# A change to a kernel

A Trainium2 kernel in raw Bass. Each change is traced through the code before it is run; then its result is given, and at the end why.

## The inputs

From the reference program:

~~~python
D_MODEL = 1024
BATCH = 1
SEQ = 512
DEPTH = 2
GRID_W = 64
CTX_LEN = 256
N_MIXERS = 4
MIX_DIFF, MIX_GMLP, MIX_NATTEN, MIX_FOURIER = 0, 1, 2, 3
CTX_READERS = (MIX_DIFF, MIX_NATTEN)
EPS = 1e-6
NEG_INF = -1e30
ROPE_BASE = 10000.0
DA_HEADS = 8
DA_HEAD_DIM = 64
DA_V_DIM = 2 * DA_HEAD_DIM
DA_WIDTH = DA_HEADS * DA_V_DIM
DA_Q_BLOCK = 128
GM_CHUNK = 128
GM_GROUPS = 8
GM_WIDTH = 2 * D_MODEL
GM_GROUP_DIM = GM_WIDTH // GM_GROUPS
NA_HEADS = 16
NA_HEAD_DIM = D_MODEL // NA_HEADS
NA_WIDTH = NA_HEADS * NA_HEAD_DIM
NA_WIN_R = 8
NA_WIN_C = 16
NA_COL_BLOCK = 16
NA_COL_BAND = 2 * NA_COL_BLOCK
FN_GROUPS = 4
N_EXPERTS = 16
EXPERT_DIM = D_MODEL
EC_CAPACITY_FACTOR = 2
kernel_name = 'hybrid_diffusion_trunk'
_drawn_inputs = setup_inputs
def setup_inputs(seed: int = 0) -> dict:
    key = jax.random.key(seed)
    keys = iter(jax.random.split(key, 40))
    def nrm(shape, scale):
        return jax.random.normal(next(keys), shape, jnp.float32) * scale
    def gain(shape):
        return 1.0 + nrm(shape, 0.02)
    n_a, n_b, n_c, n_d = [len(range(kind, DEPTH, N_MIXERS)) for kind in range(N_MIXERS)]
    d = D_MODEL
    return {
        'x': nrm((BATCH, SEQ, d), 1.0),
        'c': nrm((BATCH, d), 1.0),
        'ctx': nrm((BATCH, CTX_LEN, d), 1.0),
        'c_ctx': nrm((d,), 1.0),
        'ada_w': nrm((DEPTH, d, 6 * d), 0.5 * d ** -0.5),
        'ada_b': nrm((DEPTH, 6 * d), 0.01),
        'mixer_norm_g': gain((DEPTH, d)),
        'moe_norm_g': gain((DEPTH, d)),
        'router_w': nrm((DEPTH, d, N_EXPERTS), d ** -0.5),
        'moe_w_gate': nrm((DEPTH, N_EXPERTS, d, EXPERT_DIM), d ** -0.5),
        'moe_w_up': nrm((DEPTH, N_EXPERTS, d, EXPERT_DIM), d ** -0.5),
        'moe_w_down': nrm((DEPTH, N_EXPERTS, EXPERT_DIM, d), EXPERT_DIM ** -0.5),
        'da_w_in': nrm((n_a, d, 3 * DA_WIDTH), d ** -0.5),
        'da_lambda_q1': nrm((n_a, DA_HEAD_DIM), 0.1),
        'da_lambda_k1': nrm((n_a, DA_HEAD_DIM), 0.1),
        'da_lambda_q2': nrm((n_a, DA_HEAD_DIM), 0.1),
        'da_lambda_k2': nrm((n_a, DA_HEAD_DIM), 0.1),
        'da_subln_g': gain((n_a, DA_V_DIM)),
        'da_w_out': nrm((n_a, DA_WIDTH, d), DA_WIDTH ** -0.5),
        'gm_w_in': nrm((n_b, d, 2 * GM_WIDTH), d ** -0.5),
        'gm_v_g': gain((n_b, GM_WIDTH)),
        'gm_w_s': nrm((n_b, GM_GROUPS, GM_CHUNK, GM_CHUNK), GM_CHUNK ** -0.5),
        'gm_b_s': 1.0 + nrm((n_b, GM_GROUPS, GM_CHUNK), 0.02),
        'gm_w_out': nrm((n_b, GM_WIDTH, d), GM_WIDTH ** -0.5),
        'na_w_in': nrm((n_c, d, 3 * NA_WIDTH), d ** -0.5),
        'na_rpb': nrm((n_c, NA_HEADS, 2 * NA_WIN_R - 1, 2 * NA_WIN_C - 1), 0.1),
        'na_w_out': nrm((n_c, NA_WIDTH, d), NA_WIDTH ** -0.5),
        'fn_w_out': nrm((n_d, d, d), d ** -0.5),
        'final_norm_g': gain((d,)),
    }
def setup_inputs(seed=0):
    import zlib
    import numpy as np
    out = dict(_drawn_inputs(seed))
    spreads = {}
    factors = {'ada_b': 3.028,
     'mixer_norm_g': 6.823,
     'moe_norm_g': 6.159,
     'da_lambda_q1': 6.556,
     'da_lambda_k1': 8.0,
     'da_lambda_q2': 6.363,
     'da_lambda_k2': 8.0,
     'da_subln_g': 8.0,
     'gm_v_g': 8.0,
     'gm_b_s': 8.0,
     'final_norm_g': 2.719}
    for name, (base, spread) in spreads.items():
        noise = np.random.default_rng([zlib.crc32(name.encode()), seed]).standard_normal(out[name].shape)
        drawn = base * np.exp(spread * noise) if base else spread * noise
        out[name] = jnp.asarray(drawn.astype(out[name].dtype))
    for name, factor in factors.items():
        out[name] = (out[name] * factor).astype(out[name].dtype)
    return out
~~~

## The kernel

This version passes the check below. Parts that the changes do not touch are left out, as marked.

~~~python
from contextlib import ExitStack
import numpy as np
import concourse.bass as bass
from concourse import mybir
F32 = mybir.dt.float32
F32R = mybir.dt.float32r
BF16 = mybir.dt.bfloat16
I32 = mybir.dt.int32
ALU = mybir.AluOpType
ACT = mybir.ActivationFunctionType
AX = mybir.AxisListType
P = 128
D = 1024
DT = D // P
SEQ = 512
TT = SEQ // P
CTX = 256
CT = CTX // P
KEYS = CTX + SEQ
# ... lines 20 to 22 left out
HEADS = 8
HD = 64
LAM_INIT = 0.2
SUB_SCALE = 1.0 - LAM_INIT
GW = 2048
GROUPS = 8
NE = 16
CAP = 64
KB = 1024
R_C, R_CC, R_MIX, R_MOE, R_FIN, R_SUB, R_VG, R_N = 0, 8, 16, 32, 48, 56, 57, 73
def rope_tables():
# ... lines 34 to 37 left out
    cos, sin = np.zeros((P, SEQ), np.float32), np.zeros((P, SEQ), np.float32)
    for p in range(P):
        r = p % HD
        ang = ((rows if r < 32 else cols) * inv[r % 16]).astype(np.float32)
        cos[p] = np.cos(ang)
        sin[p] = np.sin(ang) * (-1.0 if r % 32 < 16 else 1.0)
    return cos, sin
def shape_constants():
    cos, sin = rope_tables()
# ... lines 47 to 53 stand in the diff
        return nc.alloc_sbuf_tensor_at(name, shape, dt, offset=base + int(kb * KB))
    cursor = [16 * KB]
    def small(name, shape, dt=F32):
        a = nc.alloc_sbuf_tensor_at(name, shape, dt, offset=base + cursor[0])
        size = int(np.prod(shape[1:])) * (2 if dt == BF16 else 4)
        cursor[0] += (size + 31) // 32 * 32
        assert cursor[0] <= 26 * KB
        return a
    def sem(name):
        return ctx.enter_context(nc.semaphore(name))
    XT = at("XT", 0, [P, DT, SEQ])
    ident = small("ident", [P, P])
# ... lines 66 to 71 stand in the diff
    CT2 = small("CT2", [P, 96])
    silu_c = small("silu_c", [P, DT, 32])
    MOD = small("MOD", [P, 2, 48])
    MODC = small("MODC", [P, 16])
    coef = small("coef", [P, 5, DT])
    rw = small("rw", [P, 2, DT, NE])
    lam4 = at("lam4", 120, [P, 4, HD])
    shift_rw = small("shift_rw", [P, DT, NE])
    const_lg = small("const_lg", [P, NE])
# ... lines 81 to 84 left out
    ny = small("ny", [P, HEADS * TT])
# ... lines 86 to 91 left out
    AFF = small("AFF", [P, TT, NE])
    PM = small("PM", [P, TT, NE])
    MB = small("MB", [P, TT, NE], BF16)
    LG = small("LG", [P, TT, NE])
    st4 = small("st4", [P, 2, TT])
    aff_c = small("aff_c", [P, 2])
    vsq = small("vsq", [P, TT, 4])
    XR = at("XR", 58, [P, TT, D])
    CR = at("CR", 74, [P, CT, D])
# ... lines 101 to 120 left out
    COS = at("COS", 198, [P, SEQ])
    SIN = at("SIN", 200, [P, SEQ])
    QT = at("QT", 202, [P, KEYS])
# ... lines 124 to 130 left out
    E = [at(f"E{i}", 162 + 6 * i, [P, 2, KEYS]) for i in range(4)]
# ... lines 132 to 134 left out
    DGA = [at("DGA0", 42, [P, TT, P]), at("DGA1", 44, [P, TT, P])]
    OHh = at("OHh", 122, [P, HEADS, SEQ], F32R)
    OHl = at("OHl", 138, [P, HEADS, SEQ], F32R)
    rawo = [at(f"rawo_{i}", (50, 54, 186, 190, 194, 198, 202, 186)[i], [P, 2, 512]) for i in range(8)]
    stoh = [at(f"stoh_{i}", 154 + 8 * i, [P, 2, 512], F32R) for i in range(2)]
# ... lines 140 to 155 stand in the diff
    HIDT = at("HIDT", 186, [P, TT, P])
    YS = at("YS", 188, [P, D])
    YH = at("YH", 192, [P, D], F32R)
    YL = at("YL", 196, [P, D], F32R)
    H1h = at("H1h", 26, [P, DT, SEQ], F32R)
    H1l = at("H1l", 42, [P, DT, SEQ], F32R)
# ... lines 162 to 182 stand in the diff
    bank = [ctx.enter_context(nc.psum_tensor(f"bank{i}", [P, 512], F32)) for i in range(2)]
    sc_a = ctx.enter_context(nc.psum_tensor("sc_a", [P, 1536], F32))
    sc_b = ctx.enter_context(nc.psum_tensor("sc_b", [P, 1536], F32))
    SCP = [sc_a, sc_b]
    PB = [bank[0][:, :], bank[1][:, :]] + [s[:, 512 * i:512 * i + 512] for s in SCP for i in range(3)]
    s_small = sem("small_loads_landed")
    s_xload = sem("x_landed")
    s_cload = sem("ctx_landed")
# ... lines 191 to 216 left out
    nx, nc_, nm0, ng, nm1 = Norm(0, 0), Norm(1, 1), Norm(2, 2), Norm(3, 2), Norm(4, 3)
# ... lines 218 to 222 left out
    s_evv = sem("v_sums_copied")
    s_shuf = sem("rope_halves_swapped")
# ... lines 225 to 231 stand in the diff
        if not isinstance(n, int) or n > 0:
            eng.wait_ge(s, n)
    class Chain:
        def __init__(self, eng, s):
            self.eng, self.s, self.n = eng, s, 0
        def link(self, ins):
            ins.then_inc(self.s, 1)
            self.n = self.n + 1
            self.eng.wait_ge(self.s, self.n)
# ... lines 241 to 247 left out
    for r0, name in ((R_C, "c"), (R_CC, "c_ctx"), (R_MIX, "mixer_norm_g"), (R_MOE, "moe_norm_g"), (R_FIN, "final_norm_g"),
                     (R_SUB, "da_subln_g"), (R_VG, "gm_v_g")):
        src = t[name] if len(t[name].shape) == 1 else t[name].rearrange("a n -> (a n)")
        rows = src.rearrange("(r p) -> r p", p=P)
# ... lines 252 to 258 stand in the diff
                    for i, name in enumerate(("da_lambda_q1", "da_lambda_k1", "da_lambda_q2", "da_lambda_k2"))]
    SMALL = 16 * len(SMALL_LOADS)
    def three(out_, wh, wl, xh, xl, first, last, **kw):
        nc.tensor.matmul(out_, wh, xh, start=first, stop=False, **kw)
        nc.tensor.matmul(out_, wh, xl, start=False, stop=False, **kw)
        return nc.tensor.matmul(out_, wl, xh, start=False, stop=last, **kw)
    def pe_sums(pe, N, sq, acc, tokens):
# ... lines 266 to 271 left out
        mm.then_inc(N["sums"], 1)
# ... lines 273 to 276 left out
    def rsqrt(ch, sums, n, scale):
        v, y, a = nv[:, 0:n], ny[:, 0:n], na[:, 0:n]
        ch.link(nc.vector.tensor_scalar(v, sums, scale, EPS, ALU.mult, ALU.add))
        ch.link(nc.vector.tensor_scalar(y.bitcast(I32), v.bitcast(I32), 1, None, ALU.logical_shift_right))
        ch.link(nc.vector.tensor_scalar(y.bitcast(I32), y.bitcast(I32), -1.0, float(0x5F3759DF), ALU.mult, ALU.add))
        for _ in range(3):
            ch.link(nc.vector.tensor_tensor(a, y, y, ALU.mult))
            ch.link(nc.vector.scalar_tensor_tensor(a, a, -0.5, v, ALU.mult, ALU.mult))
            ch.link(nc.vector.scalar_tensor_tensor(y, a, 1.5, y, ALU.add, ALU.mult))
    def diagonal(dg, n, done):
        for i in range(n):
            ins = nc.vector.tensor_scalar(dg[:, i, :], ident[:, :], ny[:, i:i + 1], None, ALU.mult)
        ins.then_inc(done, 1)
    def act_squares(act, N, src, sq, tokens, ready=None):
        for d in range(DT):
            if ready is not None:
                act.wait_ge(ready[0], ready[1](d))
            nc.scalar.activation(sq[:, d, 0:tokens], src[:, d, 0:tokens], ACT.Square).then_inc(N["squares"], 1)
    def sp_projections(sp):
        sp.dma_start(XR[:, :, :], t["x"][0].rearrange("(a p) n -> p a n", p=P)).then_inc(s_xload, 16)
        sp.dma_start(CR[:, :, :], t["ctx"][0].rearrange("(a p) n -> p a n", p=P)).then_inc(s_cload, 16)
        def first_sweep(layer, m, used):
            if m + used >= RA:
                sp.wait_ge(s_ada, m + used - RA + 1)
# ... lines 301 to 306 stand in the diff
            for step in range(2):
                for kind, m, half in STEP:
                    if kind == "w":
                        k = step * 6 + m * 2 + half
                        sp.wait_ge(s_lo, body * 12 + (k + 1))
                        src = t["da_w_in"][0, half * 512:half * 512 + 512, :].rearrange("(a p) n -> p a n", p=P)
                        sp.dma_start(raww[k % RW_][:, :, :], src[:, :, bass.ds(body * 512 + (m * D + step * 256), 256)]
                                     ).then_inc(s_wland[k % RW_], 16)
                    else:
                        k = step * 16 + m
                        sp.wait_ge(s_ada, body * 32 + (HEAD_PIECES + k - RA + 1))
                        kt, c0 = m // 2, (step + 1) * 2048 + m % 2 * 1024
                        src = t["ada_w"][bass.ds(body, 1), kt * P:(kt + 1) * P, c0:c0 + 1024]
                        sp.dma_start(rawa[k % RA][:, :], src.rearrange("a p n -> p (a n)")).then_inc(
# ... lines 321 to 417 left out
        for dst, src in SMALL_LOADS:
# ... lines 419 to 438 left out
        def hi(body, k):
            act.wait_ge(s_wland[k % RW_], body * 64 + (k // RW_ + 1) * 16)
            act.wait_ge(s_pw, body * 12 + (k + 1))
            nc.scalar.activation(st0h[k % 2][:, :, :], raww[k % RW_][:, :, :], ACT.Copy).then_inc(s_hi, 1)
# ... lines 443 to 463 left out
        src = PB[7].rearrange("p (b g r) -> p g b r", b=4, g=4)[:, :, :, r]
# ... lines 465 to 490 left out
        for N, src, u, b in ((nx, XT, U0, 0), (nc_, CXT, UC0, 3)):
# ... lines 492 to 512 left out
    def dve_projections(dve):
        with dve.Fori(0, 2) as body:
            for step in range(2):
                for r in range(4):
# ... lines 517 to 532 left out
                    nc.vector.tensor_tensor(dst, dst, RT[:, :], ALU.add).then_inc(s_rope, 1)
# ... lines 534 to 542 left out
    def pool_head(pool):
        nc.gpsimd.memset(ones[:, :], 1.0).then_inc(s_const, 1)
        nc.gpsimd.memset(silu_c[:, :, :], 0.0).then_inc(s_const, 1)
        nc.gpsimd.memset(ones_b[:, 0:32], 1.0).then_inc(s_lo, RW_)
# ... lines 547 to 553 stand in the diff
        def lo(body, k):
            pool.wait_ge(s_hi, body * 12 + (k + 1))
            nc.gpsimd.tensor_tensor(st0l[k % 2][:, :, :], raww[k % RW_][:, :, :], st0h[k % 2][:, :, :],
                                    ALU.subtract).then_inc(s_lo, 1)
# ... lines 558 to 746 left out
        def lo(head, count, b):
            q = QF[:, head, :].rearrange("p a n -> p (a n)")
            k = KF[:, head, :].rearrange("p a n -> p (a n)")
            for n, (dst, src, hi) in enumerate(((Ql[b][0:HD, 0, :], q[0:HD, :], Qh[b][0:HD, 0, :]),
                                                (Ql[b][HD:P, 1, :], q[HD:P, :], Qh[b][HD:P, 1, :]),
                                                (Kl[b][:, :], k, Kh[b][:, :]))):
                pool.wait_ge(s_qkh, count + (n + 1))
                if n > 0:
                    pool.wait_ge(s_qkl, count + n)
                nc.gpsimd.tensor_tensor(dst, src, hi, ALU.subtract).then_inc(s_qkl, 1)
            pool.wait_ge(s_qkl, count + 3)
# ... lines 758 to 778 left out
    s_xo = sem("attention_added_to_stream")
# ... lines 780 to 825 left out
        def hi(n):
            split_piece(act, n, rawo[n][:, :, :], stoh[n % 2][:, :, :], (s_oland[n], 16), s_opw, s_ohi)
# ... lines 828 to 841 left out
    def dve_out_projection(dve, ch):
# ... lines 843 to 860 left out
        for h in range(HEADS):
# ... lines 862 to 867 left out
            nc.vector.tensor_tensor(OHl[:, h, :], OF[:, h, :], OHh[:, h, :], ALU.subtract).then_inc(s_ohl, 1)
        dve_router_weights(ch, 0)
        dve_add_to_stream(dve, s_opw, 0, 16, (4, 0), s_xo)
    def dve_add_to_stream(dve, used, layer, gate, banks, done):
        for d in range(DT):
# ... lines 873 to 875 left out
            nc.vector.scalar_tensor_tensor(XT[:, d, :], PB[banks[d // 4] + d % 4], g, XT[:, d, :], ALU.mult,
                                           ALU.add).then_inc(done, 1)
    PAIRS = NE // 2
# ... lines 879 to 889 stand in the diff
            used=("expert_piece_used", PAIRS * PIECES), sg=("silu_ready", NE), hid=("hidden_ready", NE),
            hidm=("hidden_turned", NE), hidt=("hidden_by_feature_ready", NE), ys=("outputs_scaled", 2 * NE),
            yh=("outputs_hi_ready", PAIRS), yl=("outputs_lo_ready", PAIRS), sc=("outputs_scattered", PAIRS * DT),
            acc=("outputs_added", (PAIRS - 1) * DT), add=("experts_added_to_stream", DT))
# ... lines 894 to 910 left out
    def sp_moe(sp, L, before):
        S = ME[L]
        def load(i, r):
            name = ("moe_w_gate", "moe_w_up", "moe_w_down")[r % 6 // 2]
            src = t[name][L, bass.ds(i * 2 + r // 6, 1), r % 2 * 512:r % 2 * 512 + 512, :]
            sp.dma_start(RING[L][r % WR][:, :, :], src.rearrange("e (a p) n -> p (e a) n", p=P)).then_inc(
# ... lines 917 to 923 left out
        with sp.Fori(1, PAIRS) as i:
            for r in range(PIECES):
# ... lines 926 to 985 stand in the diff
        for d in range(DT):
            if d == 0:
                pe.wait_ge(*S("afc", i))
            if d >= 2:
                if isinstance(i, int) and i == PAIRS:
                    pe.wait_ge(*S("add", d - 1))
# ... lines 992 to 996 left out
    def pe_moe(pe, L):
        S = ME[L]
        def pair(i, first, last):
            for a in range(2):
                for m in range(3):
                    if m == 2:
                        if a == 0:
# ... lines 1004 to 1010 stand in the diff
                                pe.wait_ge(*S("acc", i * DT))
                            for e in range(2):
# ... lines 1013 to 1019 stand in the diff
                            mm.then_inc(S["afm"], 1)
                            pe.wait_ge(*S("sm", i + 1))
                        elif not last:
                            pe.wait_ge(*S("oh", i + 2))
# ... lines 1024 to 1052 left out
        over_pairs(pe, pair)
        pe_scatter(pe, S, PAIRS)
# ... lines 1055 to 1073 stand in the diff
        act.wait_ge(*S("gath", count))
        for d in range(4):
            ins = nc.scalar.activation(XS[:, d, :], PB[4][:, d * P:d * P + P], ACT.Identity,
                                       bias=MOD[:, L, 24 + d:25 + d], scale=coef[:, 2 + 2 * L, d:d + 1])
        ins.then_inc(S["xsa"], 1)
    def act_moe(act, L):
        S = ME[L]
        def pair(i, first, last):
            for a in range(2):
# ... lines 1083 to 1106 left out
                for half in range(2):
                    rows = slice(half * 64, half * 64 + 64)
                    nc.scalar.activation(YS[a * 64:a * 64 + 64, half * 512:half * 512 + 512], PB[2][rows, :], ACT.Copy,
                                         scale=aff_c[rows, a:a + 1]).then_inc(S["ys"], 1)
# ... lines 1111 to 1113 left out
            nc.scalar.activation(YH[:, :], YS[:, :], ACT.Copy).then_inc(S["yh"], 1)
        over_pairs(act, pair)
    def dve_one_hots(S, e):
        for j in range(TT):
            for a in range(2):
                ins = nc.vector.tensor_scalar(OH[:, j, a * CAP:a * CAP + CAP], slots[:, :], PM[:, j, e(a)], None,
                                              ALU.is_equal)
        ins.then_inc(S["oh"], 1)
    def dve_router_weights(ch, L):
        S = ME[L]
        n = 2 + 2 * L
        dve_coef(ch, n, MOD[:, L, 32:40], CT1[:, R_MOE + 8 * L:R_MOE + 8 * L + 8])
# ... lines 1126 to 1143 stand in the diff
        dve.wait_ge(*S("soft", 1))
        for i in range(TT):
            ins = nc.vector.tensor_scalar(LG[:, i, :], LG[:, i, :], st4[:, 0, i:i + 1], None, ALU.subtract)
        ins.then_inc(S["soft"], 1)
        nc.vector.tensor_copy(na[:, 0:TT], ny[:, 0:TT]).then_inc(S["fac"], 1)
        dve.wait_ge(*S("soft", 3))
        ch.link(nc.vector.tensor_reduce(st4[:, 1, :], LG[:, :, :], AX.X, ALU.add))
        ch.link(nc.vector.reciprocal(st4[:, 0, :], st4[:, 1, :]))
# ... lines 1152 to 1179 stand in the diff
        dve_gathered(dve, L, 1)
    def dve_gathered(dve, L, count):
        S = ME[L]
        dve.wait_ge(*S("gath", count))
        for d in range(4, DT):
            ins = nc.vector.tensor_scalar(XS[:, d, :], PB[5][:, (d - 4) * P:(d - 3) * P], coef[:, 2 + 2 * L, d:d + 1],
                                          MOD[:, L, 24 + d:25 + d], ALU.mult, ALU.add)
        ins.then_inc(S["xsb"], 1)
    def dve_moe(dve, L):
        S = ME[L]
        dve.wait_ge(*S("zero", 1))
        def add(i):
# ... lines 1192 to 1196 left out
        def pair(i, first, last):
# ... lines 1198 to 1218 left out
            nc.vector.tensor_tensor(YL[:, :], YS[:, :], YH[:, :], ALU.subtract).then_inc(S["yl"], 1)
        over_pairs(dve, pair)
        for d in range(DT):
            dve.wait_ge(*S("sc", (PAIRS - 1) * DT + d + 1))
            nc.vector.scalar_tensor_tensor(XT[:, d, :], PB[6 + d % 2], MOD[:, L, 40 + d:41 + d], XT[:, d, :], ALU.mult,
                                           ALU.add).then_inc(S["add"], 1)
    V_PIECES = U_PIECES = GW // 512 * (DT // 2)
    O_PIECES = D // 512 * (GW // P // 2)
    s_gland = [sem(f"gmlp_w_landed_{i}") for i in range(RAWG)]
    s_ghi = sem("gmlp_w_hi_ready")
# ... lines 1229 to 1242 stand in the diff
    s_gh = sem("gated_hi_ready")
    s_gl = sem("gated_lo_ready")
    s_xg = sem("gmlp_added_to_stream")
    V_AHEAD = 8
    def sp_gmlp(sp):
        sp.wait_ge(*ME[0]("used", PAIRS * PIECES))
# ... lines 1249 to 1251 left out
        sp.wait_ge(*ME[0]("sc", PAIRS * DT))
        sp.wait_ge(*ME[0]("yl", PAIRS))
        for n in range(V_PIECES + U_PIECES + O_PIECES):
            if n >= RAWG:
                sp.wait_ge(s_glo, n - RAWG + 1)
            if n < V_PIECES + U_PIECES:
                c = GW + n // 4 * 512 if n < V_PIECES else (n - V_PIECES) // 4 * 512
                src = t["gm_w_in"][0, n % 4 * 256:n % 4 * 256 + 256, c:c + 512]
# ... lines 1260 to 1269 left out
    def pe_gmlp(pe):
        pe_sums(pe, ng, SQ1, PB[0], SEQ)
        pe.wait_ge(*ng("diag", 1))
# ... lines 1273 to 1278 left out
        with pe.Fori(0, 2) as body:
            for c in range(2):
                for n in range(4):
                    pe.wait_ge(s_glo, body * 8 + (c * 4 + n + 1))
                    for j in range(2):
                        kt = 2 * n + j
# ... lines 1285 to 1291 stand in the diff
                    mm.then_inc(s_gused, 1)
        for c in range(4):
            for n in range(4):
                pe.wait_ge(s_glo, V_PIECES + c * 4 + n + 1)
                for j in range(2):
                    kt = 2 * n + j
# ... lines 1298 to 1304 stand in the diff
                        mm = three(PB[m], stgh[n % 2][:, j, w], stgl[n % 2][:, j, w], H1h[:, kt, :], H1l[:, kt, :],
                                   kt == 0, kt == DT - 1)
                mm.then_inc(s_gused, 1)
# ... lines 1308 to 1321 stand in the diff
            pe.wait_ge(s_glo, V_PIECES + U_PIECES + n + 1)
            for j in range(2):
                kt = 2 * kp + j
                if chunk == 0:
                    pe.wait_ge(s_gl, kt + 1)
                for m in range(4):
                    if kt == 0:
                        if chunk == 0:
                            pe.wait_ge(s_ut, 12 + m + 1)
# ... lines 1331 to 1340 stand in the diff
            split_piece(act, n, rawg[n % RAWG][:, :, :], stgh[n % 2][:, :, :], (s_gland[n % RAWG], (n // RAWG + 1) * 16),
                        s_gused, s_ghi)
# ... lines 1343 to 1345 left out
        for d in range(DT):
            act.wait_ge(*ng("scaled", d + 1))
            nc.scalar.activation(H1h[:, d, :], U1[:, d, :], ACT.Identity, bias=MOD[:, 1, d:d + 1]).then_inc(ng["hi"], 1)
        act.wait_ge(s_ws, 1)
        for i in range(2):
            src = PB[2 + i].rearrange("p (a n) -> p a n", a=4)
# ... lines 1352 to 1364 stand in the diff
                act.wait_ge(s_gt, 2 * (4 * (c - 1) + m) + 2)
            nc.scalar.activation(UT[:, m, :], PB[m], ACT.Gelu_apprx_tanh).then_inc(s_ut, 1)
        for n in range(2, V_PIECES + U_PIECES + O_PIECES):
            c = n // 4 - 1
            if 0 <= c < 4 and n % 4 in (1, 2):
                for i in range(2):
                    v_tile(c, 2 * (n % 4 - 1) + i)
# ... lines 1372 to 1383 stand in the diff
        dve.wait_ge(*ng("sums", 1))
        rsqrt(ch, PB[0][:, 0:TT], TT, 1.0 / D)
        diagonal(DG1, TT, ng["diag"])
        dve.wait_ge(*ng("spread", 1))
        dve.wait_ge(*ME[0]("add", DT))
        for d in range(DT + 1):
            if d < DT:
                nc.vector.scalar_tensor_tensor(U1[:, d, :], XT[:, d, :], coef[:, 3, d:d + 1], PB[1], ALU.mult,
                                               ALU.mult).then_inc(ng["scaled"], 1)
            if d > 0:
# ... lines 1394 to 1415 stand in the diff
            if f >= 2:
                dve.wait_ge(s_gl, f - 1)
            for i in range(TT):
                tok = slice(i * P, i * P + P)
                ins = nc.vector.scalar_tensor_tensor(buf[:, tok], PB[4 + f % 4][:, tok], CT1[:, R_VG + f:R_VG + f + 1],
                                                     BSB[:, f // 2, :], ALU.mult, ALU.add)
            ins.then_inc(s_gt, 1)
            dve.wait_ge(s_gt, 2 * f + 1)
# ... lines 1424 to 1433 stand in the diff
                dve.wait_ge(s_gused, V_PIECES + U_PIECES + 8 * (d // 4 + 1))
            nc.vector.scalar_tensor_tensor(XT[:, d, :], PB[d], MOD[:, 1, 16 + d:17 + d], XT[:, d, :], ALU.mult,
                                           ALU.add).then_inc(s_xg, 1)
# ... lines 1437 to 1544 left out
        ch = Chain(dve, s_dve)
# ... lines 1546 to 1578 left out
        dtype = _mybir.dt.from_np(a.dtype)
# ... lines 1580 to 1583 left out
~~~

## The check

Each version is built for the chip and then run in the instruction-level simulator with its race detector on. The run must end, and the outputs must be finite and agree with the reference within bounds. A version can fail by a data race, a semaphore race, a deadlock, NaN or inf, wrong values, a read of memory that it has not written, or a refusal by the build. The simulator fills memory that was never written with NaN and refuses most reads of bytes that still belong to an earlier tile.

## Change 1, to the kernel above

~~~diff
--- before.py
+++ after.py
@@ -47,7 +47,8 @@
     ident = np.eye(P, dtype=np.float32)
     tri = np.triu(np.ones((P, P), np.float32))
     slots = np.broadcast_to(np.arange(1, CAP + 1, dtype=np.float32), (P, CAP))
-    return np.ascontiguousarray(np.concatenate([cos, sin, ident, tri, slots], axis=1))
+    select = np.tile(np.eye(32, dtype=np.float32), (4, 1))
+    return np.ascontiguousarray(np.concatenate([cos, sin, ident, tri, slots, select], axis=1))
 def build(nc, ctx, t, out):
     base = 16512
     def at(name, kb, shape, dt=F32):
@@ -66,6 +67,7 @@
     ident_r = small("ident_r", [P, P], F32R)
     ones = small("ones", [P, P])
     slots = small("slots", [P, CAP])
+    select = small("select", [P, 32])
     tri = small("tri", [P, P], BF16)
     ones_b = small("ones_b", [P, P], BF16)
     CT1 = small("CT1", [P, R_N])
@@ -140,16 +142,17 @@
     stol = [at(f"stol_{i}", 158 + 8 * i, [P, 2, 512], F32R) for i in range(2)]
     WR = 6
     ring = [at(f"ring_{i}", 26 + 16 * i, [P, 4, D]) for i in range(WR)]
-    HHt = at("HHt", 122, [P, TT, D], F32R)
-    HLt = at("HLt", 138, [P, TT, D], F32R)
+    XTM = at("XTM", 122, [P, TT, D])
     ACC = at("ACC", 154, [P, DT, SEQ])
     SQ = at("SQ", 170, [P, DT, SEQ])
-    DG = at("DG", 186, [P, TT, P])
+    SUMC = at("SUMC", 186, [P, SEQ])
+    LOGC = at("LOGC", 188, [P, SEQ])
+    rw_pad = at("rw_pad", 206, [P, DT, 32])
     WK = at("WK", 200, [NE, SEQ])
     MKT = at("MKT", 202, [NE, SEQ])
     M8 = at("M8", 204, [NE, 8])
     XS = at("XS", 170, [P, DT, P])
-    OH = at("OH", 178, [P, TT, P], F32R)
+    OH = at("OH", 178, [P, TT, P])
     SM = at("SM", 180, [P, SEQ], F32R)
     SG = at("SG", 182, [P, SEQ])
     HID = at("HID", 184, [P, SEQ])
@@ -162,21 +165,20 @@
     U1 = at("U1", 58, [P, DT, SEQ])
     SQ1 = at("SQ1", 74, [P, DT, SEQ])
     DG1 = at("DG1", 94, [P, TT, P])
-    RWh = at("RWh", 58, [P, TT, D], F32R)
-    RWl = at("RWl", 74, [P, TT, D], F32R)
+    RW1 = at("RW1", 58, [P, TT, D])
     WSR = at("WSR", 90, [P, GROUPS, P])
     UT = at("UT", 90, [P, 4, SEQ])
     WST = at("WST", 98, [P, GROUPS, P])
     BSB = at("BSB", 102, [P, GROUPS, P])
     stgh = [at(f"stgh_{i}", 106 + 8 * i, [P, 2, 512], F32R) for i in range(2)]
     stgl = [at(f"stgl_{i}", 110 + 8 * i, [P, 2, 512], F32R) for i in range(2)]
-    VH = at("VH", 122, [P, 16, TT, P], F32R)
-    VL = at("VL", 154, [P, 16, TT, P], F32R)
+    V1 = at("V1", 122, [P, 16, TT, P])
+    GH = at("GH", 122, [P, 16, SEQ], F32R)
+    GL = at("GL", 154, [P, 16, SEQ], F32R)
     RAWG = 4
     rawg = [at(f"rawg_{i}", 186 + 4 * i, [P, 2, 512]) for i in range(RAWG)]
     VT = at("VT", 202, [P, 512])
     GT = at("GT", 204, [P, 512])
-    SQV = at("SQV", 94, [P, 512])
     FG = at("FG", 26, [P, DT, SEQ])
     FO = at("FO", 42, [P, TT, D])
     FSQ = at("FSQ", 58, [P, DT, SEQ])
@@ -225,7 +227,7 @@
     s_sin = sem("rope_sine_applied")
     s_cos = sem("rope_cosine_applied")
     s_rope = sem("rope_done")
-    s_vl = sem("v_lo_ready")
+    s_gel = sem("v_activated")
     s_lam = sem("lambda_exponentials_ready")
     s_lamr = sem("lambda_sums_ready")
     def need(eng, s, n):
@@ -252,7 +254,7 @@
         SMALL_LOADS.append((ROWS1[r0:r0 + rows.shape[0], :], rows))
     SMALL_LOADS.append((ROWS2[:, :], t["ada_b"].rearrange("a n -> (a n)").rearrange("(r p) -> r p", p=P)))
     SMALL_LOADS += [(ident[:, :], t["shape_constants"][:, 1024:1152]), (TRI0[:, :], t["shape_constants"][:, 1152:1280]),
-                    (slots[:, :], t["shape_constants"][:, 1280:1344]), (COS[:, :], t["shape_constants"][:, 0:512]),
+                    (slots[:, :], t["shape_constants"][:, 1280:1344]), (select[:, :], t["shape_constants"][:, 1344:1376]), (COS[:, :], t["shape_constants"][:, 0:512]),
                     (SIN[:, :], t["shape_constants"][:, 512:1024])]
     SMALL_LOADS += [(rw[:, i, :, :], t["router_w"][i].rearrange("(a p) n -> p a n", p=P)) for i in range(2)]
     SMALL_LOADS += [(lam4[:, i, :], t[name].partition_broadcast(P).rearrange("p a n -> p (a n)"))
@@ -301,6 +303,7 @@
             c0 = m % 2 * 1024
             sp.dma_start(rawa[m % RA][:, :], t["ada_w"][layer, m // 2 * P:m // 2 * P + P, c0:c0 + 1024]).then_inc(
                 s_aland[m % RA], 16)
+        sp.wait_ge(s_cload, 16)
         for m in range(16):
             first_sweep(0, m, 0)
         with sp.Fori(0, 2) as body:
@@ -547,7 +550,7 @@
         nc.gpsimd.memset(ones_b[:, 32:64], 1.0).then_inc(s_pw, 2)
         nc.gpsimd.memset(ones_b[:, 64:96], 1.0).then_inc(s_evv, 3)
         nc.gpsimd.memset(ones_b[:, 96:112], 1.0).then_inc(s_evk, 2)
-        nc.gpsimd.memset(ones_b[:, 112:120], 1.0).then_inc(s_vl, 8)
+        nc.gpsimd.memset(ones_b[:, 112:120], 1.0).then_inc(s_gel, 8)
         nc.gpsimd.memset(ones_b[:, 120:124], 1.0).then_inc(s_shuf, 1)
         nc.gpsimd.memset(ones_b[:, 124:128], 1.0).then_inc(s_rope, 1)
     def pool_projections(pool):
@@ -879,11 +882,11 @@
     PIECES = 12
     class Signals:
         KINDS = dict(
-            rwc=("router_weights_ready", 2), fac=("token_factors_ready", 1), soft=("router_softmax_chain", 3), aff=("affinities_ready", 1),
+            rwc=("router_weights_ready", 3), fac=("token_factors_ready", 1), soft=("router_softmax_chain", 3), aff=("affinities_ready", 1),
             afft=("affinities_turned", 1), wk=("affinities_by_expert", 1), mask=("chosen_ready", 1),
             maskt=("chosen_turned", 1), mb=("chosen_in_bf16", 1), rank=("ranks_summed", 1),
-            hb=("token_blocks_turned", 2 * TT), hh=("token_blocks_hi_ready", 2 * TT),
-            hl=("token_blocks_lo_ready", 2 * TT), zero=("sums_zeroed", 1), oh=("one_hots_ready", PAIRS),
+            hb=("token_blocks_turned", 2 * TT), tm=("token_blocks_ready", 2 * TT), parts=("row_parts_summed", 1),
+            pc0=("square_sums_copied", 1), pc1=("logit_parts_copied", 1), zero=("sums_zeroed", 1), oh=("one_hots_ready", PAIRS),
             smt=("one_hots_turned", PAIRS), sm=("one_hots_by_slot_ready", PAIRS), afm=("slot_affinities_summed", PAIRS),
             afc=("slot_affinities_ready", PAIRS), gath=("tokens_gathered", PAIRS),
             xsa=("gathered_first_half_copied", PAIRS), xsb=("gathered_second_half_copied", PAIRS),
@@ -926,60 +929,66 @@
                 sp.wait_ge(*S("used", i * PIECES + (r - WR + 1)))
                 load(i, r)
     FREE = [(4, 5, 6, 7, 0, 1, 2, 3), (0, 1, 2, 3, 4, 5, 6, 7)]
-    LG0 = 16
-    CONST0 = LG0 + TT * NE
+    CONST0 = TT * NE
+    SUM0 = CONST0 + NE
+    BLOCK = (2, 3, 4, 0)
     def pe_moe_head(pe, L, N, added):
         S, F = ME[L], FREE[L]
-        sums = PB[F[0]]
-        pe.wait_ge(*S("rwc", 2))
+        pe.wait_ge(*S("rwc", 3))
         for d in range(DT):
+            pe.wait_ge(added, max(d, 1) + 1)
+            g, h = d % 4 * 32, (d + 2) % 4 * 32
+            nc.tensor.matmul(PB[F[1]][g:g + 32, :], rw_pad[:, d, :], XT[:, d, :], start=(d < 4), stop=(d >= 4))
             pe.wait_ge(*N("squares", d + 1))
-            for i in range(TT):
-                nc.tensor.matmul(sums[:, i:i + 1], SQ[:, d, i * P:i * P + P], ones[:, 0:1], start=(d == 0 and i == 0),
-                                 stop=(d == DT - 1), skip_group_check=True)
-            for i in range(TT):
-                nc.tensor.matmul(sums[:, LG0 + i * NE:LG0 + i * NE + NE], XT[:, d, i * P:i * P + P],
-                                 rw[:, L, d, :], start=False, stop=(d == DT - 1), skip_group_check=True)
-            mm = nc.tensor.matmul(sums[:, CONST0:CONST0 + NE], ones[:, :], shift_rw[:, d, :], start=False,
-                                  stop=(d == DT - 1), skip_group_check=True)
+            mm = nc.tensor.matmul(PB[F[0]][h:h + 32, :], ones[:, 0:32], SQ[:, d, :], start=(d < 4), stop=(d >= 4))
+        mm.then_inc(S["parts"], 1)
+        small = PB[F[5]]
+        nc.tensor.matmul(small[:, CONST0:CONST0 + NE], ones[:, :], const_lg[:, :], start=True, stop=True,
+                         skip_group_check=True)
+        pe.wait_ge(*S("pc0", 1))
+        for i in range(TT):
+            nc.tensor.matmul(small[:, SUM0 + i:SUM0 + i + 1], SUMC[:, i * P:i * P + P], select[:, 0:1], start=False,
+                             stop=True, skip_group_check=True)
+        pe.wait_ge(*S("pc1", 1))
+        for i in range(TT):
+            mm = nc.tensor.matmul(small[:, i * NE:i * NE + NE], LOGC[:, i * P:i * P + P], select[:, 0:NE],
+                                  start=False, stop=True, skip_group_check=True)
         mm.then_inc(N["sums"], 1)
         def tokens(n):
             i, half = n % TT, n // TT
-            pe.wait_ge(added, half * 4 + 4 + (n == 3))
             if n >= 4:
-                pe.wait_ge(*S("hl", n - 3))
+                pe.wait_ge(*S("tm", n - 3))
             for j in range(4):
-                mm = nc.tensor.transpose(PB[F[1 + n % 4]][:, j * P:j * P + P], XT[:, half * 4 + j, i * P:i * P + P],
-                                         ident[:, :])
+                mm = nc.tensor.transpose(PB[F[BLOCK[n % 4]]][:, j * P:j * P + P],
+                                         XT[:, half * 4 + j, i * P:i * P + P], ident[:, :])
             mm.then_inc(S["hb"], 1)
         for n in range(4):
             tokens(n)
         pe.wait_ge(*S("aff", 1))
         for i in range(TT):
-            mm = nc.tensor.transpose(PB[F[5]][0:NE, i * P:i * P + P], AFF[:, i, :], ident[:, :])
+            mm = nc.tensor.transpose(PB[F[6]][0:NE, i * P:i * P + P], AFF[:, i, :], ident[:, :])
         mm.then_inc(S["afft"], 1)
         for n in range(4, 8):
             tokens(n)
         pe.wait_ge(*S("mask", 1))
         for i in range(TT):
-            mm = nc.tensor.transpose(PB[F[6]][:, i * NE:i * NE + NE], MKT[:, i * P:i * P + P], ident[0:NE, 0:NE])
+            mm = nc.tensor.transpose(PB[F[7]][:, i * NE:i * NE + NE], MKT[:, i * P:i * P + P], ident[0:NE, 0:NE])
         mm.then_inc(S["maskt"], 1)
         pe.wait_ge(*S("mb", 1))
         for i in range(TT):
             for j in range(i + 1):
-                mm = nc.tensor.matmul(PB[F[7]][:, i * NE:i * NE + NE], tri[:, :] if j == i else ones_b[:, :],
+                mm = nc.tensor.matmul(PB[F[5]][:, i * NE:i * NE + NE], tri[:, :] if j == i else ones_b[:, :],
                                       MB[:, j, :], start=(i == 0), stop=(j == i), skip_group_check=True)
         mm.then_inc(S["rank"], 1)
         pe.wait_ge(*S("oh", 1))
-        pe.wait_ge(*S("hl", 2 * TT))
+        pe.wait_ge(*S("tm", 2 * TT))
         pe_gather(S)
     def pe_gather(S):
         for d in range(DT):
-            for p, part in enumerate((HHt, HLt)):
-                for j in range(TT):
-                    mm = nc.tensor.matmul(PB[4 + d // 4][:, d % 4 * P:d % 4 * P + P], part[:, j, d * P:d * P + P],
-                                          OH[:, j, :], start=(d % 4 == 0 and p == 0 and j == 0),
-                                          stop=(p == 1 and j == TT - 1), skip_group_check=True)
+            for j in range(TT):
+                mm = nc.tensor.matmul(PB[4 + d // 4][:, d % 4 * P:d % 4 * P + P], XTM[:, j, d * P:d * P + P],
+                                      OH[:, j, :], start=(d % 4 == 0 and j == 0), stop=(j == TT - 1),
+                                      skip_group_check=True)
         mm.then_inc(S["gath"], 1)
     def pe_scatter(pe, S, i):
         pe.wait_ge(*S("yl", i))
@@ -1004,7 +1013,7 @@
                             if not first:
                                 pe_scatter(pe, S, i)
                             for j in range(TT):
-                                mm = nc.tensor.transpose(PB[3][:, j * P:j * P + P], OH[:, j, :].bitcast(F32),
+                                mm = nc.tensor.transpose(PB[3][:, j * P:j * P + P], OH[:, j, :],
                                                          ident[:, :])
                             mm.then_inc(S["smt"], 1)
                             if not first:
@@ -1013,7 +1022,7 @@
                                 for j in range(TT):
                                     for half in range(2):
                                         mm = nc.tensor.matmul(PB[6][half * 64:half * 64 + 64, e * NE:e * NE + NE],
-                                                              OH[:, j, e * 64:e * 64 + 64].bitcast(F32),
+                                                              OH[:, j, e * 64:e * 64 + 64],
                                                               AFF[:, j, :],
                                                               start=(e == 0 and j == 0), stop=(j == TT - 1),
                                                               skip_group_check=True)
@@ -1055,19 +1064,21 @@
     def act_moe_head(act, L, N, added):
         S, F = ME[L], FREE[L]
         act_squares(act, N, XT, SQ, SEQ, (added, lambda d: d + 1))
-        def hi(n):
+        act.wait_ge(*S("parts", 1))
+        nc.scalar.activation(LOGC[:, :], PB[F[1]], ACT.Copy).then_inc(S["pc1"], 1)
+        def tokens(n):
             act.wait_ge(*S("hb", n + 1))
             i, half = n % TT, n // TT * 512
-            nc.scalar.activation(HHt[:, i, half:half + 512], PB[F[1 + n % 4]], ACT.Copy, scale=ny[:, i:i + 1]).then_inc(
-                S["hh"], 1)
+            nc.scalar.activation(XTM[:, i, half:half + 512], PB[F[BLOCK[n % 4]]], ACT.Copy,
+                                 scale=ny[:, i:i + 1]).then_inc(S["tm"], 1)
         act.wait_ge(*S("soft", 2))
         nc.scalar.activation(LG[:, :, :], LG[:, :, :], ACT.Exp).then_inc(S["soft"], 1)
         act.wait_ge(*S("fac", 1))
-        hi(0)
+        tokens(0)
         act.wait_ge(*S("afft", 1))
-        nc.scalar.activation(WK[:, :], PB[F[5]][0:NE, :], ACT.Copy).then_inc(S["wk"], 1)
+        nc.scalar.activation(WK[:, :], PB[F[6]][0:NE, :], ACT.Copy).then_inc(S["wk"], 1)
         for n in range(1, 2 * TT):
-            hi(n)
+            tokens(n)
         act_gathered(act, L, 1)
     def act_gathered(act, L, count):
         S = ME[L]
@@ -1126,18 +1137,23 @@
         for d in range(DT):
             ins = nc.vector.tensor_scalar(shift_rw[:, d, :], rw[:, L, d, :], MOD[:, L, 24 + d:25 + d], None, ALU.mult)
         ins.then_inc(S["rwc"], 1)
+        nc.vector.memset(rw_pad[:, :, NE:32], 0.0)
+        for d in range(DT):
+            ins = nc.vector.tensor_scalar(rw_pad[:, d, 0:NE], rw[:, L, d, :], coef[:, n, d:d + 1], None, ALU.mult)
+        ins.then_inc(S["rwc"], 1)
         ch.eng.wait_ge(*S("rwc", 1))
-        for d in range(DT):
-            ins = nc.vector.tensor_scalar(rw[:, L, d, :], rw[:, L, d, :], coef[:, n, d:d + 1], None, ALU.mult)
-        ins.then_inc(S["rwc"], 1)
+        nc.vector.tensor_reduce(const_lg[:, :], shift_rw.rearrange("p a n -> p n a"), AX.X, ALU.add).then_inc(
+            S["rwc"], 1)
     def dve_moe_head(dve, ch, L, N, added):
         S, F = ME[L], FREE[L]
-        sums = PB[F[0]]
+        dve.wait_ge(*S("parts", 1))
+        nc.vector.tensor_copy(SUMC[:, :], PB[F[0]]).then_inc(S["pc0"], 1)
+        sums = PB[F[5]]
         dve.wait_ge(*N("sums", 1))
-        rsqrt(ch, sums[:, 0:TT], TT, 1.0 / D)
+        rsqrt(ch, sums[:, SUM0:SUM0 + TT], TT, 1.0 / D)
         ch.link(nc.vector.tensor_copy(const_lg[:, :], sums[:, CONST0:CONST0 + NE]))
         for i in range(TT):
-            lg = sums[:, LG0 + i * NE:LG0 + i * NE + NE]
+            lg = sums[:, i * NE:i * NE + NE]
             ins = nc.vector.scalar_tensor_tensor(LG[:, i, :], lg, ny[:, i:i + 1], const_lg[:, :], ALU.mult, ALU.add)
         ch.link(ins)
         nc.vector.tensor_reduce(st4[:, 0, :], LG[:, :, :], AX.X, ALU.max).then_inc(S["soft"], 1)
@@ -1152,28 +1168,17 @@
         for i in range(TT):
             ins = nc.vector.tensor_scalar(AFF[:, i, :], LG[:, i, :], st4[:, 0, i:i + 1], None, ALU.mult)
         ins.then_inc(S["aff"], 1)
-        def lo(n):
-            i, half = n % TT, n // TT * 512
-            dve.wait_ge(*S("hh", n + 1))
-            nc.vector.scalar_tensor_tensor(HLt[:, i, half:half + 512], PB[F[1 + n % 4]], ny[:, i:i + 1],
-                                           HHt[:, i, half:half + 512], ALU.mult, ALU.subtract).then_inc(S["hl"], 1)
         dve.wait_ge(*S("wk", 1))
         for n in range(CAP // 8):
             ch.link(nc.vector.max(M8[:, :], WK[:, :]))
             ch.link(nc.vector.match_replace(WK[:, :], M8[:, :], WK[:, :], -1.0))
-            if n in (2, 3, 4, 5):
-                lo(n - 2)
         nc.vector.tensor_scalar(MKT[:, :], WK[:, :], 0.0, None, ALU.is_lt).then_inc(S["mask"], 1)
-        lo(4)
-        lo(5)
         dve.wait_ge(*S("maskt", 1))
-        nc.vector.tensor_copy(MB[:, :, :], PB[F[6]][:, 0:TT * NE].rearrange("p (a n) -> p a n", a=TT)).then_inc(
+        nc.vector.tensor_copy(MB[:, :, :], PB[F[7]][:, 0:TT * NE].rearrange("p (a n) -> p a n", a=TT)).then_inc(
             S["mb"], 1)
-        lo(6)
-        lo(7)
         dve.wait_ge(*S("mb", 1))
         dve.wait_ge(*S("rank", 1))
-        ch.link(nc.vector.tensor_tensor(PM[:, :, :], PB[F[7]][:, 0:TT * NE].rearrange("p (a n) -> p a n", a=TT),
+        ch.link(nc.vector.tensor_tensor(PM[:, :, :], PB[F[5]][:, 0:TT * NE].rearrange("p (a n) -> p a n", a=TT),
                                         MB[:, :, :], ALU.mult))
         dve_one_hots(S, lambda a: slice(a, a + 1))
         nc.vector.memset(ACC[:, :, :], 0.0).then_inc(S["zero"], 1)
@@ -1229,14 +1234,10 @@
     s_glo = sem("gmlp_w_lo_ready")
     s_gused = sem("gmlp_w_piece_used")
     s_gs = sem("spatial_weights_landed")
-    s_gel = sem("v_activated")
     s_vsq = sem("v_squared")
-    s_vh = sem("v_hi_ready")
     s_ws = sem("spatial_weights_turned")
     s_wc = sem("spatial_weights_copied")
-    s_rms = sem("v_factors_ready")
-    s_rh = sem("spatial_hi_ready")
-    s_rl = sem("spatial_lo_ready")
+    s_rl = sem("scaled_spatial_weights_ready")
     s_ut = sem("u_activated")
     s_sv = sem("gates_summed")
     s_gt = sem("gate_chain")
@@ -1285,7 +1286,7 @@
                         pe.wait_ge(*ng("lo", kt + 1))
                         for i in range(TT):
                             if kt == 0:
-                                pe.wait_ge(s_vl, body * 8 + (c * 4 + i + 1))
+                                pe.wait_ge(s_gel, body * 8 + (c * 4 + i + 1))
                             tok = slice(i * P, i * P + P)
                             mm = three(PB[4 * c + i], H1h[:, kt, tok], H1l[:, kt, tok], stgh[n % 2][:, j, :],
                                        stgl[n % 2][:, j, :], kt == 0, kt == DT - 1)
@@ -1298,7 +1299,7 @@
                     for m in range(4):
                         if kt == 0:
                             if c == 0:
-                                pe.wait_ge(s_vl, V_AHEAD + 8 + m + 1)
+                                pe.wait_ge(s_gel, V_AHEAD + 8 + m + 1)
                             else:
                                 pe.wait_ge(s_ut, (c - 1) * 4 + m + 1)
                         w = slice(m * P, m * P + P)
@@ -1308,14 +1309,14 @@
             for m in range(4):
                 f = 4 * c + m
                 if c == 0:
-                    pe.wait_ge(s_vl, V_AHEAD + 16)
+                    pe.wait_ge(s_gel, V_AHEAD + 16)
                     pe.wait_ge(s_rl, TT)
                 else:
                     pe.wait_ge(s_gt, 2 * (f - 4) + 1)
                 g = slice(f // 2 * P, f // 2 * P + P)
                 for i in range(TT):
-                    mm = three(PB[4 + m][:, i * P:i * P + P], VH[:, f, i, :], VL[:, f, i, :], RWh[:, i, g],
-                               RWl[:, i, g], i == 0, i == TT - 1, skip_group_check=True)
+                    mm = nc.tensor.matmul(PB[4 + m][:, i * P:i * P + P], V1[:, f, i, :], RW1[:, i, g], start=(i == 0),
+                                          stop=True, skip_group_check=True)
                 mm.then_inc(s_sv, 1)
         for n in range(O_PIECES):
             chunk, kp = n // 8, n % 8
@@ -1331,10 +1332,8 @@
                         else:
                             pe.wait_ge(s_gt, 2 * (12 + m) + 1)
                     w = slice(m * P, m * P + P)
-                    gh = VH[:, kt, :, :].rearrange("p a n -> p (a n)")
-                    gl = VL[:, kt, :, :].rearrange("p a n -> p (a n)")
-                    mm = three(PB[4 * chunk + m], stgh[n % 2][:, j, w], stgl[n % 2][:, j, w], gh, gl, kt == 0,
-                               kt == GW // P - 1)
+                    mm = three(PB[4 * chunk + m], stgh[n % 2][:, j, w], stgl[n % 2][:, j, w], GH[:, kt, :],
+                               GL[:, kt, :], kt == 0, kt == GW // P - 1)
             mm.then_inc(s_gused, 1)
     def act_gmlp(act):
         def hi(n):
@@ -1352,13 +1351,14 @@
             nc.scalar.activation(WST[:, 4 * i:4 * i + 4, :], src, ACT.Copy).then_inc(s_wc, 1)
         def v_tile(c, i):
             n = 4 * c + i
-            buf = (VT, GT)[n % 2]
             act.wait_ge(s_gused, 4 * c + 4)
-            need(act, s_vl, V_AHEAD + n - 1 if n >= 2 else 0)
-            need(act, s_vsq, n - 1)
-            nc.scalar.activation(buf[:, :], PB[4 * (c % 2) + i], ACT.Gelu_apprx_tanh).then_inc(s_gel, 1)
-            act.wait_ge(s_gel, n + 1)
-            nc.scalar.activation(SQV[:, :], buf[:, :], ACT.Square, accum_out=vsq[:, i, c:c + 1]).then_inc(s_vsq, 1)
+            v = V1[:, 4 * c:4 * c + 4, i, :]
+            src = PB[4 * (c % 2) + i].rearrange("p (a n) -> p a n", a=4)
+            nc.scalar.activation(v, src, ACT.Gelu_apprx_tanh).then_inc(s_gel, 1)
+            act.wait_ge(s_gel, V_AHEAD + n + 1)
+            need(act, s_vsq, n)
+            nc.scalar.activation(VT.rearrange("p (a n) -> p a n", a=4), v, ACT.Square,
+                                 accum_out=vsq[:, i, c:c + 1]).then_inc(s_vsq, 1)
         def u_tile(c, m):
             act.wait_ge(s_gused, V_PIECES + 4 * c + 4)
             if c > 0:
@@ -1372,12 +1372,6 @@
             if 4 <= c < 8 and n % 4 == 1:
                 for i in range(4):
                     u_tile(c - 4, i)
-            if n == V_PIECES + 3:
-                act.wait_ge(s_rms, 1)
-                act.wait_ge(*ng("lo", DT))
-                for i in range(TT):
-                    nc.scalar.activation(RWh[:, i, :], WST.rearrange("p g n -> p (g n)"), ACT.Copy,
-                                         scale=ny[:, i:i + 1]).then_inc(s_rh, 1)
             hi(n)
     def dve_gmlp(dve, ch):
         dve_coef(ch, 3, MOD[:, 1, 8:16], CT1[:, R_MIX + 8:R_MIX + 16])
@@ -1394,22 +1388,12 @@
                 dve.wait_ge(*ng("hi", d))
                 nc.vector.scalar_tensor_tensor(H1l[:, d - 1, :], U1[:, d - 1, :], MOD[:, 1, d - 1:d],
                                                H1h[:, d - 1, :], ALU.add, ALU.subtract).then_inc(ng["lo"], 1)
-        for n in range(16):
-            c, i = n // TT, n % TT
-            buf = (VT, GT)[n % 2].rearrange("p (a n) -> p a n", a=4)
-            dve.wait_ge(s_gel, n + 1)
-            nc.vector.tensor_copy(VH[:, 4 * c:4 * c + 4, i, :], buf).then_inc(s_vh, 1)
-            dve.wait_ge(s_vh, n + 1)
-            nc.vector.tensor_tensor(VL[:, 4 * c:4 * c + 4, i, :], buf, VH[:, 4 * c:4 * c + 4, i, :],
-                                    ALU.subtract).then_inc(s_vl, 1)
         dve.wait_ge(s_vsq, 16)
         ch.link(nc.vector.tensor_reduce(nv[:, 0:TT], vsq[:, :, :], AX.X, ALU.add))
         rsqrt(ch, nv[:, 0:TT], TT, 1.0 / GW)
-        nc.vector.tensor_scalar(st4[:, 0, :], ny[:, 0:TT], 1.0, None, ALU.mult).then_inc(s_rms, 1)
         for i in range(TT):
-            dve.wait_ge(s_rh, i + 1)
-            nc.vector.scalar_tensor_tensor(RWl[:, i, :], WST.rearrange("p g n -> p (g n)"), ny[:, i:i + 1],
-                                           RWh[:, i, :], ALU.mult, ALU.subtract).then_inc(s_rl, 1)
+            nc.vector.tensor_scalar(RW1[:, i, :], WST.rearrange("p g n -> p (g n)"), ny[:, i:i + 1], None,
+                                    ALU.mult).then_inc(s_rl, 1)
         for f in range(GW // P):
             buf = (VT, GT)[f % 2]
             dve.wait_ge(s_sv, f + 1)
@@ -1424,10 +1408,9 @@
             dve.wait_ge(s_ut, f + 1)
             nc.vector.tensor_tensor(buf[:, :], buf[:, :], UT[:, f % 4, :], ALU.mult).then_inc(s_gt, 1)
             dve.wait_ge(s_gt, 2 * f + 2)
-            hi, lo = (v[:, f, :, :].rearrange("p a n -> p (a n)") for v in (VH, VL))
-            nc.vector.tensor_copy(hi, buf[:, :]).then_inc(s_gh, 1)
+            nc.vector.tensor_copy(GH[:, f, :], buf[:, :]).then_inc(s_gh, 1)
             dve.wait_ge(s_gh, f + 1)
-            nc.vector.tensor_tensor(lo, buf[:, :], hi, ALU.subtract).then_inc(s_gl, 1)
+            nc.vector.tensor_tensor(GL[:, f, :], buf[:, :], GH[:, f, :], ALU.subtract).then_inc(s_gl, 1)
         dve_router_weights(ch, 1)
         for d in range(DT):
             if d % 4 == 0:
~~~

### Trace

1. Hunks in order.
- `select`, a [128,32] stack of four 32×32 identities, is appended at columns 1344:1376, allocated by `small`, and loaded.
- `HHt`/`HLt` become `XTM` (122 KiB). `DG` gives way to `SUMC` (186), `LOGC` (188), `rw_pad` (206). `OH` becomes F32.
- `RWh`/`RWl` become `RW1` (58). `VH`/`VL` become `V1` (122, F32), with `GH` (122) and `GL` (154) as F32R. `SQV` goes.
- `s_vl` becomes `s_gel`, preset to 8.
- `sp.wait_ge(s_cload, 16)` is added.
- Signals: `rwc` 3, new `tm`, `parts`, `pc0`, `pc1`.
- `pe_moe_head`: quadrant matmuls into `F[1]`, `F[0]`, fold into `F[5]`, banks renumbered through `BLOCK`.
- `pe_gather` is single pass; bitcasts are dropped.
- ACT and DVE router heads are rewritten, `lo` is removed.
- gMLP: Gelu writes `V1` directly, spatial matmul is single, the `RWh` block and the DVE split loop are removed.

2. Space. 16512 + 206·1024 + 8·32·4 = 16512 + 210944 + 1024 = 228480 bytes, under 229376 (224 KiB). `rw_pad` at 206 lies past `QT` (202 to 205), `GT` (204 to 206) and `rawo_6` (202 to 206). `select` adds 128 bytes to the small area, whose total cannot be formed: lines 81 to 84 and 86 to 91 are left out. `SMALL` follows `len(SMALL_LOADS)`.

3. `rwc`. The first increment follows the `shift_rw` loop, the second the `rw_pad` loop, the third the reduce, which waits for count 1. PE waits for 3, the total of all increments, so `rw_pad` and `const_lg` are both complete. The memset on columns 16:32 is disjoint from the 0:16 writes and precedes a signalling instruction on the same queue. In layer 1 the reduce overwrites `const_lg` long after the layer 0 chain links.

4. First PE loop. d=0: g=0, h=64; d=1: g=32, h=96; d=2: g=64, h=0; d=3: g=96, h=32; d=4 to 7 repeat with `start=False`. The Trainium skill's page "PSUM — Partial Sum Buffer" states that a start clears bits only in the quadrants written, so the four groups per bank are independent. Output starts 0/32/64/96 are column tile positions. All partitions of both banks are written. Is `XT[:, d]` ready? `pe.wait_ge(added, max(d, 1) + 1)` covers d+1. Bank reuse in layer 1: `F[0]`=0, `F[1]`=1 are read by the adds d=0, 1; the wait for 2 at d=0 covers both. Layer 0 uses banks 4, 5, read by `banks[0] + d % 4` at d=0, 1: the same wait. `F[5]` is bank 1 in layer 0 (add d=5) and bank 5 in layer 1 (add d=5), covered by `added` 8 at d=7.

5. Fold. `CONST0`=64, `SUM0`=80. The constant matmul with `start=True` clears bank `F[5]` on all quadrants; the later ones overwrite disjoint columns 80:84 and 0:64. `select[:, 0:1]` is 1 at partitions 0, 32, 64, 96, summing four partial square sums; `select[:, 0:NE]` sums expert e from partitions e+32q. Padded rows of `LOGC` are zeros from the memset. `pc0` and `pc1` guard the reads. DVE copies the result over `const_lg` after `N("sums")`, which follows the PE read. Values match.

6. Token blocks. `BLOCK` gives `F[2]`, `F[3]`, `F[4]`, `F[0]`. `tokens(3)` overwrites `F[0]` after `pc0` was waited on. For n=4 to 7, `tm` n−3 frees the bank of n−4. `F[6]` and `F[7]` are free after `added` 8. The rank matmuls write `F[5]` after `mb`, and DVE's last read of that bank was linked before `aff`. Gather into banks 4, 5 follows `tm` 8; in layer 1 bank 5 is `F[5]`, read into `PM` by a link before `oh`. ACT reads `ny` after `fac`.

7. `SUMC` and `LOGC` overlay `HIDT`/`YS` (layer 0 experts) and `rawg_0` (186 to 190). In layer 1 they are written after `parts`, which follows all `s_gused` pieces, each preceded by PE's wait on `s_glo`. Closed by that chain. `rawo` in layer 0 is covered likewise through PE; those lines are left out.

8. `s_gel`. Preset 8. PE body 0, c=0, i=0 waits 1; body 1, c=0, i=0 waits 9, the first Gelu, which read bank 0; the last waits 16, bank 7. U pieces wait 17+m, the Gelus of c=2 on banks 0 to 3. Spatial waits 24, all sixteen. The ACT wait `V_AHEAD + n + 1` orders Square after Gelu; `need(act, s_vsq, n)` orders the `VT` rewrites. DVE writes `VT` only after `s_vsq` 16. Is `V1` over `XTM`/`ACC` safe? `v_tile` waits `s_gused`, behind PE's expert work and `add`; `V1` spans only 122 to 154.

9. Removed ACT block: its waits were `s_rms` and `ng("lo", DT)`. `RW1` (58 to 74) overlays `U1`. Readers of `U1`: ACT `H1h`, whose completion DVE waited through `ng("hi", d)` up to 8, and DVE `H1l`. PE waits `ng("lo", kt + 1)` up to 8 before `s_gused`, ACT then signals `s_vsq`, and DVE waits `s_vsq` 16. Ordered. DVE's read of `WST` was formerly ordered by ACT's queue and `s_rh`. Now DVE reads it after `s_vsq` 16; ACT wrote it earlier on its queue with `s_wc`. The PSUM page states the ScalarE queue is strict FIFO, and the Squares come many instructions later; any `s_wc` wait is not printed.

10. Spatial matmul. `start=(i == 0)` clears bank 4+m; i=1 to 3 overwrite disjoint columns. Each is a single product `V1[:, f, i, :]` by `RW1[:, i, g]`. `GH[:, f, :]` holds the same bytes as `V1[:, f]` (2 KiB each); DVE writes it after `s_sv` f+1, and PE reads it after `s_gl` kt+1. Every `GH` and `GL` slice is written under its own name first. The out-projection begins after all sixteen spatial groups in PE order. Banks 4 to 7 at c=0 are freed by `s_gel` 24.

11. Operand types. `XTM`/`OH`, `V1`/`RW1`, `rw_pad`/`XT` pair F32 with F32; `GH`/`GL` are F32R written by VectorE and paired with F32R weights. `GH` aliases F32 `V1` under a separate name; whether the build objects, the Trainium skill does not say. `OH` is rewritten in `dve_moe`, whose waits are left out. `added` in layer 0 must be `s_xo`, counting 8.

12. `sp.wait_ge(s_cload, 16)` waits on a DMA issued just above on SP, so it cannot deadlock. The removed `lo` carried only `hh` waits, now unused; `act_moe` and `dve_moe` show no use of `hh` or `hl`.

13. Weighing. No certain fault emerged. The riskiest new access is the DVE write of `GH[:, f, :]` over `V1`, closed by `dve.wait_ge(s_sv, f + 1)`; next are the `WST` read, resting on ACT queue order before `s_vsq`, and the quadrant matmuls, closed by the `added` wait. A possible race or build refusal on column-tiled fp32 matmuls remains. The forecast is a pass.

Verdict before the run: it passes the check (chance of passing: 66 in 100).

### Result

The version passed the check.

## Why change 1 passed

A near version failed with a data race:

~~~text
PsumBankConflict: PSUM bank conflict (core 0): PE WRITE(sc_b) and the earlier DVE READ(sc_b) both use PSUM bank 5, partitions 0-31, and nothing orders them: the earlier instruction is DVE instruction #482 and engine PE is only synchronized with DVE instructions through #481.
[cut]
~~~

From that version to this one:

~~~diff
--- before.py
+++ after.py
@@ -937,5 +937,5 @@
         pe.wait_ge(*S("rwc", 3))
         for d in range(DT):
-            pe.wait_ge(added, d + 1)
+            pe.wait_ge(added, max(d, 1) + 1)
             g, h = d % 4 * 32, (d + 2) % 4 * 32
             nc.tensor.matmul(PB[F[1]][g:g + 32, :], rw_pad[:, d, :], XT[:, d, :], start=(d < 4), stop=(d >= 4))
~~~

The weakest place is the first trip of the d loop in `pe_moe_head`. At d=0 the matmul into `PB[F[1]][g:g + 32, :]` has g=0. In layer 0, `FREE` gives `F[1]`=5, and `PB[5]` is the first 512 columns of `sc_b`. `dve_add_to_stream`, called with `(4, 0)`, reads `PB[banks[d // 4] + d % 4]`: bank 4 at d=0, bank 5 at d=1. Count 1 of `added` frees bank 4 only. `pe.wait_ge(added, max(d, 1) + 1)` asks for 2 at d=0, which also covers the read of bank 5. Layer 1 has the same shape: `F[1]`=1, read as `PB[d]` at d=1.

The near version waits for `d + 1`, so 1 at d=0. Its message names PE writing `sc_b`, bank 5, partitions 0-31, against DVE instruction #482 with PE synchronized only through #481: likely the adds d=1 and d=0.

The rule comes from the message and agrees with the Trainium skill, "PSUM — Partial Sum Buffer": two engines in one bank and quadrant need a semaphore between them; a collision raises an error and gives wrong reads. The pass is a simulator result; the chip is not run.

The trace in hindsight. The forecast was right. Step 4 decided it: "the wait for 2 at d=0 covers both" banks, 4 and 5 in layer 0, 0 and 1 in layer 1. Step 13 ranked this wait behind the `GH` write, though the near version failed here. Steps 2, 7, 9, 11 and 12 rested partly on left-out lines: the small-area total, `rawo`, an `s_wc` wait, the waits of `dve_moe`, `added` being `s_xo`, uses of `hh` and `hl`. The pass settles, for build and simulator only, the doubts on the `GH`/`V1` alias, column-tiled fp32 matmuls and the `WST` read.

To carry over. When a change gives a loop's first matmul a different PSUM bank, find which increment of the awaited semaphore belongs to the last reader of that bank. The count that makes the SBUF input ready can be one short of the count that frees the bank.
